# Hybrid layer: convolution and gated state branches, layer norms, feed-forward network

A Trainium2 kernel in Tile, and a series of changes to it. Each change is traced through the code, then its result is given.

The kernel keeps 256 prompt tokens and 32 sample tokens along the free dimension and runs the large weight matrices through one list, `blocks`, of weight blocks. Each block is loaded into a `raw` tile and split by ScalarE and VectorE into F32R parts `hi` and `lo`; `matmuls` then multiplies them with the high and low parts of the activations and accumulates in PSUM tiles of tag "acc". The `evac` functions of a group run at later block indices through `at`, and the generator `side` advances the gate and state work (`gates`, `gdn`) between blocks. After the two branches are merged, `wo_evac` stores the residual, centred and scaled for the first norm, in `dh` and `dl`, and `normal` stores the normalized rows there. Four chunks of `up` and `down` groups then add the feed-forward result into `acc`, except for the last `down` group, which has no `evac`. Tiles of one tag share slots, and the order between engines follows from the recorded accesses to each tile.

## The inputs

The reference program's inputs, by name, type and shape:

~~~text
x_prompt: float32 [1, 256, 2048]
x_sample: float32 [8, 4, 2048]
state_conv_a: float32 [1, 8, 2, 1024]
state_gdn_conv: float32 [1, 8, 3, 3072]
state_gdn: float32 [1, 8, 8, 128, 128]
w_in: float32 [1, 2048, 11280]
conv_a_w: float32 [1, 3, 1024]
gdn_conv_w: float32 [1, 4, 3072]
a_log: float32 [1, 8]
dt_bias: float32 [1, 8]
gdn_norm_w: float32 [1, 128]
w_a_out: float32 [1, 1024, 2048]
w_b_out: float32 [1, 1024, 2048]
w_o: float32 [1, 2048, 2048]
ln1_g: float32 [1, 2048]
ln1_b: float32 [1, 2048]
w_up: float32 [1, 2048, 8192]
w_down: float32 [1, 8192, 2048]
ln2_g: float32 [1, 2048]
ln2_b: float32 [1, 2048]
~~~

## The kernel

This version passes the check below. Parts that the changes do not touch are left out, as marked.

~~~python
from contextlib import ExitStack
import numpy as np
import concourse.bass as bass
import concourse.tile as tile
from concourse import mybir
from concourse._compat import with_exitstack
F32 = mybir.dt.float32
F32R = mybir.dt.float32r
I32 = mybir.dt.int32
AF = mybir.ActivationFunctionType
ALU = mybir.AluOpType
PSUM = bass.MemoryType.PSUM
P = 128
D = 2048
NP_ = 256
NS = 32
NT = NP_ + NS
NX = NT + 2
KT = D // P
H = 8
DFF = 8192
ALPHA = 2.0 ** 0.25
LN_EPS = 1e-5
NORM_EPS = 1e-6
INV_D = 1.0 / D
C_GB, C_GC, C_H, C_Q, C_K, C_V, C_Z, C_BA, C_MA, C_MB = (
    0, 1024, 2048, 3072, 4096, 5120, 6144, 7168, 7184, 9232)
GW = 256
KB = 4
AHEAD = 3
# ... lines 31 to 85 left out
CF, CF_AT, CI, CI_AT = _constants()
@with_exitstack
def hybrid_kernel(ctx: ExitStack, tc: tile.TileContext, A):
    nc = tc.nc
    ctx.enter_context(tc.manual_schedule())
    def pool(name, bufs=1, **kw):
        return ctx.enter_context(tc.tile_pool(name=name, bufs=bufs, **kw))
# ... lines 93 to 100 left out
    def nm(s):
        counter[0] += 1
        return f"{s}{counter[0]}"
    def gtile():
        n = nm("g")
        return gp.tile([P, 512], F32, tag="g", name=n)
    def bc(ap, n):
        sh = list(ap.shape)
        return ap.unsqueeze(len(sh)).to_broadcast(sh + [n])
    def bmid(ap, n):
        sh = list(ap.shape)
        return ap.unsqueeze(1).to_broadcast([sh[0], n] + sh[1:])
    act, dve, pe, gps, sp = nc.scalar, nc.vector, nc.tensor, nc.gpsimd, nc.sync
    def tt(out, a, b, op):
        dve.tensor_tensor(out=out, in0=a, in1=b, op=op)
    def stt(out, a, s, b, o0, o1):
        dve.scalar_tensor_tensor(out=out, in0=a, scalar=s, in1=b, op0=o0, op1=o1)
    MUL, ADD, SUB, MIN, MAX = ALU.mult, ALU.add, ALU.subtract, ALU.min, ALU.max
    w_in = A["w_in"][0]
    blocks = []
    def add_group(W, col0, row0, nk, acts, evac, width=NT, cols=GW):
        kb = KB * GW // cols
        gi = dict(W=W, col0=col0, acts=acts, evac=evac, width=width, cols=cols, kb=kb)
        for j in range(nk // kb):
            blocks.append((gi, row0 + j * kb * P, j * kb, j == 0, j == nk // kb - 1))
# ... lines 126 to 128 left out
    def at(i, f):
        due.setdefault(i, []).append(f)
    def load(i, steps=(), between=()):
# ... lines 132 to 134 left out
        t = wp.tile([P, KB, GW], F32, tag="raw", name=nm("raw"))
# ... lines 136 to 145 left out
    def split_hi(i, step=KB):
        if i < len(blocks):
            his[i] = wp.tile([P, KB, GW], F32R, tag="hi", name=nm("hi"))
            for k in range(0, KB, step):
                act.copy(his[i][:, k:k + step], raw[i][:, k:k + step])
    def split_lo(i, step=KB):
        if i < len(blocks):
            los[i] = wp.tile([P, KB, GW], F32R, tag="lo", name=nm("lo"))
            r = raw[i] if blocks[i][0].get("by_token") else raw.pop(i)
            for k in range(0, KB, step):
                tt(los[i][:, k:k + step], r[:, k:k + step], his[i][:, k:k + step], SUB)
    def matmuls(i):
# ... lines 158 to 161 left out
        if first:
            for m in members:
                m["ps"] = acp.tile([P, 2, 512], F32, tag="acc", name=nm("acc"))
        ps = members[0]["ps"]
        h, l = his.pop(i), los.pop(i)
        ah, al = gi["acts"]()
        n = gi["width"]
        kb = gi["kb"]
        h, l = (u.rearrange("p k c -> p (k c)").rearrange("p (k c) -> p k c", k=kb) for u in (h, l))
        for k in range(kb):
            xh_, xl_ = ah[:, k0 + k, 0:n], al[:, k0 + k, 0:n]
            st = first and k == 0
            en = last and k == kb - 1
            per = gi["cols"] // P // len(members)
            for u, m in enumerate(members):
                ts = [(m["ps"][:, t, 0:n], slice((per * u + t) * P, (per * u + t + 1) * P)) for t in range(per)]
                both = [(o, c, x) for o, c in ts for x in (xh_, xl_)]
                for o, c, x in both[::2] + both[1::2] if i == 0 else both:
                    pe.matmul(o, h[:, k, c], x, start=st and x is xh_, stop=False)
                for o, c in ts:
# ... lines 182 to 184 left out
        if last:
            for n, f in enumerate(gi["evac"]):
                at(i + 1 + n, lambda f=f: f(ps))
    NE, NL = CF_AT["early"], CF_AT["late"]
    cf = cp.tile([P, NE], F32, name="cf")
    ci = cp.tile([P, CI.shape[1]], I32, name="ci")
    ao0 = ap_.tile([P, 2, H, NT], F32, tag="ao", name="ao0").rearrange("p a h t -> p (a h t)")
    cfe = ao0[:, 0:NL - NE]
    ph = {}
    def cst(n):
        a, b = CF_AT[n]
        if a >= NL:
            return ph["late"][:, a - NL:b - NL]
        return cf[:, a:b] if a < NE else cfe[:, a - NE:b - NE]
    def msk(n):
        a, b = CI_AT[n]
        return ci[:, a:b]
    ident = cst("ident")
    ones = cst("ones")
    xh = xp.tile([P, KT, NT], F32R, tag="XH", name="xh")
    xl = xp.tile([P, KT, NT], F32R, tag="XL", name="xl")
    hw = cp.tile([P, 24, 28], F32, name="hw")
    hwa = cp.tile([P, 8, 19], F32, name="hwa")
    lnp = cp.tile([P, 33], F32, name="lnp")
    wbar = ao0[:, NL - NE:NL - NE + 16 * KT].rearrange("p (k c) -> p k c", c=16)
    arow = cp.tile([P, 2, 8], F32, name="arow")
    epsc = cp.tile([P, 3], F32, name="epsc")
    hmr = cp.tile([P, P], F32R, name="hmr")
    sums_d = dp.tile([4, 2, 256], F32, name="sums_d")
    srow_d = dp.tile([2, 4, 32], F32, name="srow_d")
    four_d = [dp.tile([32, 4, 4], F32, name=f"four_d{G}") for G in range(2)]
    half_d = [[dp.tile([8, 16, 64], F32, name=f"half_d{G}{h}") for h in range(2)] for G in range(2)]
    stBA = cp.tile([P, 32, 32], F32, name="stBA")
    stB, stA = stBA[:, 0:24, 0:27], stBA[:, 24:32, 0:18]
    gd = {}
    acts_x = lambda: (xh, xl)
    hooks = {}
    def conv_evac(sec, G, p):
        def piece(t):
            hh = 2 * p + t
            ti = sec * 8 + 4 * G + hh
            tl = {}
            def f(ps):
                w1 = gd["w1"][t]
                pad, cv = w1[:, 0:320], w1[:, 320:640]
                tl["cv"] = cv
                sm = pad[:, 259:315].rearrange("p (b s) -> p b s", s=7)
                act.copy(pad[:, 3:259], ps[:, t, 0:NP_])
                act.copy(sm[:, :, 0:3], hw[:, ti, 0:24].rearrange("p (b j) -> p b j", j=3))
                act.copy(sm[:, :, 3:7], ps[:, t, NP_:NT].rearrange("p (b s) -> p b s", s=4))
                c = cv[:, 0:312]
                act.mul(c, pad[:, 0:312], hw[:, ti, 24:25])
                for j in range(1, 4):
                    stt(c, pad[:, j:j + 312], hw[:, ti, 24 + j:25 + j], c, MUL, ADD)
                act.copy(stB[:, ti, :].rearrange("p (g j) -> p g j", j=3),
                         pad[:, 256:319].rearrange("p (g s) -> p g s", s=7)[:, :, 0:3])
            def f2(ps):
                cv = tl["cv"]
                cs = cv[:, 259:315].rearrange("p (b s) -> p b s", s=7)[:, :, 0:4]
                if sec == 2:
                    act.activation(gd["v", G][:, hh // 2, :, hh % 2, :],
                                   cv[:, 0:NP_].rearrange("p (c x) -> p c x", c=4), AF.Silu)
                    act.activation(gd["vs", G][:, hh], cs, AF.Silu)
                else:
                    side_ = hh % 2 if sec == 1 else 1 - hh % 2
                    act.activation(gd["kq", G][:, hh, :, side_, :],
# ... lines 251 to 254 left out
        def last(ps):
            a1(ps)
            b1(ps)
        def pair(ps):
            a0(ps)
            b0(ps)
# ... lines 261 to 274 left out
    def h_evac(p):
        def f(ps):
            hs = gd["pool"].tile([P, 2, NT], F32, tag="hs", name=nm("hs"))
            act.copy(hs, ps[:, :, 0:NT])
            gd["hs"] = hs
        return [f]
    def gc_evac(p):
        def f(ps):
            pc, cc = (w.rearrange("p (t c) -> p t c", t=2) for w in gd["w1"])
            gd["pc"], gd["cc"] = pc, cc
            hs = gd["hs"]
            if p % 2 == 0:
                gps.memset(pc[:, :, 0:2], 0.0)
            tt(pc[:, :, 2:258], ps[:, :, 0:NP_], hs[:, :, 0:NP_], MUL)
            for t in range(2):
                sm = pc[:, t, 258:306].rearrange("p (b s) -> p b s", s=6)
                act.copy(sm[:, :, 0:2], hwa[:, 2 * p + t, 0:16].rearrange("p (b j) -> p b j", j=2))
                tt(sm[:, :, 2:6], ps[:, t, NP_:NT].rearrange("p (b s) -> p b s", s=4),
                   hs[:, t, NP_:NT].rearrange("p (b s) -> p b s", s=4), MUL)
# ... lines 294 to 304 left out
    def gb_evac(p):
        def f(ps):
            cc = gd["cc"]
            tt(gd["ao"][:, 0, 2 * p:2 * p + 2, 0:NP_], ps[:, :, 0:NP_], cc[:, :, 0:NP_], MUL)
            for t in range(2):
                tt(gd["ao"][:, 0, 2 * p + t, NP_:NT].rearrange("p (b s) -> p b s", s=4),
                   ps[:, t, NP_:NT].rearrange("p (b s) -> p b s", s=4),
                   cc[:, t, 258:306].rearrange("p (b s) -> p b s", s=6)[:, :, 0:4], MUL)
            if p == 1:
                for w in gd["w1"]:
                    gps.memset(w[:, 0:3], 0.0)
        return [f]
    mark["conv"] = len(blocks)
    for p in range(4):
        if p == 2:
            kqv_groups(1)
        add_group(w_in, C_H + GW * p, 0, KT, acts_x, h_evac(p))
        add_group(w_in, C_GC + GW * p, 0, KT, acts_x, gc_evac(p))
        add_group(w_in, C_GB + GW * p, 0, KT, acts_x, gb_evac(p))
    def z_evac(p):
        def f(ps):
            sz = gd["pool"].tile([P, 2, NT], F32, tag="hs", name=nm("sz"))
            act.activation(sz, ps[:, :, 0:NT], AF.Silu)
            o = gd["ao"][:, 1, 2 * p:2 * p + 2, :]
            stt(o, sz, lnp[:, 32:33], o, MUL, MUL)
        idle = lambda ps: None
        return [idle, idle, idle, f] if p == 2 else [f]
    mark["z"] = len(blocks)
    for p in range(4):
        add_group(w_in, C_Z + GW * p, 0, KT, acts_x, z_evac(p))
    mark["merge"] = len(blocks)
    def sig_evac(ps):
        sg = ph["pool"].tile([P, 2, NT], F32, tag="sg", name=nm("sg"), bufs=2)
        act.activation(sg, ps[:, :, 0:NT], AF.Sigmoid)
        ph["sg"] = sg
    def ya_evac(p):
        def f(ps):
            tt(ph["mg"][:, 2 * p:2 * p + 2, :], ps[:, :, 0:NT], ph["sg"], MUL)
        return [f]
    def yb_evac(p):
        def f(ps):
            if p == 0:
                ph["mh"] = ph["pool"].tile([P, KT, NT], F32R, tag="R1", name="mh")
                ph["ml"] = ph["pool"].tile([P, KT, NT], F32R, tag="R2", name="ml")
            s = slice(2 * p, 2 * p + 2)
            t = ph["pool"].tile([P, 2, NT], F32, tag="yt", name=nm("yt"), bufs=2)
            tt(t, ps[:, :, 0:NT], ph["sg"], MUL)
            tt(t, t, ph["mg"][:, s, :], ADD)
            act.copy(ph["mh"][:, s, :], t)
            tt(ph["ml"][:, s, :], t, ph["mh"][:, s, :], SUB)
        return [f]
    for p in range(8):
        add_group(w_in, C_MA + GW * p, 0, KT, acts_x, [sig_evac])
        add_group(A["w_a_out"][0], GW * p, 0, 8, lambda: (ph["ah"], ph["al"]), ya_evac(p))
    for p in range(8):
        add_group(w_in, C_MB + GW * p, 0, KT, acts_x, [sig_evac])
        add_group(A["w_b_out"][0], GW * p, 0, 8, lambda: (ph["oh"], ph["ol"]), yb_evac(p))
    def wo_evac(p):
        q = slice(2 * p, 2 * p + 2)
        def resid(ps):
            pl = ph["pool"]
            if p == 0:
                ph["dl"] = pl.tile([P, KT, NX], F32R, tag="R3", name="dl")
                ph["dh"] = pl.tile([P, KT, NX], F32R, tag="R4", name="dh")
                t = ap_.tile([P, 2, H, NT], F32, tag="ao", name="lns").rearrange("p a h t -> p (a h) t")
                ph["qa"], ph["da"], ph["c"] = t[:, 0:2], t[:, 2:4], t[:, 4]
                ph["ln"] = [t[:, 5 + u] for u in range(4)]
                dh, dl = ph["dh"], ph["dl"]
                gbc = lnp[:, 0:32].rearrange("p (a k) -> p k a", a=2)
                act.copy(hmr, ones)
                act.copy(dh[:, :, NT:NX], gbc)
                tt(dl[:, :, NT:NX], gbc, dh[:, :, NT:NX], SUB)
            ph["s"] = pl.tile([P, 2, NT], F32, tag="yt", name=nm("s"), bufs=2)
            dd = ph["s"]
            stt(dd, xh[:, q, :], ALPHA, ps[:, :, 0:NT], MUL, ADD)
            stt(dd, xl[:, q, :], ALPHA, dd, MUL, ADD)
            if p:
                tt(dd, dd, bmid(ph["c"], 2), SUB)
        def centre(ps):
            tt(ph["c"], ph["s"][:, 0, :], ph["s"][:, 1, :], ADD)
            ph["chl"] = high_low(ph["c"], "sg")
        def shift(ps):
            cps = gtile()
            dd = ph["s"]
            row_sums(cps[:, 0:NT], ph["chl"])
            act.mul(ph["c"], cps[:, 0:NT], 1.0 / 256)
            tt(dd, dd, bmid(ph["c"], 2), SUB)
        def scaled(ps):
            dd, qa, da = ph["s"], ph["qa"], ph["da"]
            sd = ph["pool"].tile([P, 2, NT], F32, tag="sg", name=nm("sd"), bufs=2)
            for u in range(2):
                k = 2 * p + u
                dve.tensor_scalar(out=sd[:, u, :], in0=dd[:, u, :], scalar1=lnp[:, k:k + 1], scalar2=None, op0=MUL)
            act.copy(ph["dh"][:, q, 0:NT], sd)
            tt(ph["dl"][:, q, 0:NT], sd, ph["dh"][:, q, 0:NT], SUB)
        def sums(ps):
            dd, qa, da = ph["s"], ph["qa"], ph["da"]
            if p == 0:
                act.activation(qa, dd, AF.Square)
                act.copy(da, dd)
            else:
                s2 = ph["pool"].tile([P, 2, NT], F32, tag="sg", name=nm("sq"), bufs=2)
                act.activation(s2, dd, AF.Square)
                tt(da, da, dd, ADD)
                tt(qa, qa, s2, ADD)
        def both(*fs):
            def f(ps):
                for g in fs:
                    g(ps)
            return f
        if p == 0:
            return [resid, centre, lambda ps: None, shift, both(scaled, sums)]
        if p < 7:
            return [resid, both(scaled, sums)]
        return [both(resid, scaled, sums), halve, lambda ps: None, lambda ps: None, norms]
    def high_low(src, tag):
        t = ph["pool"].tile([P, 2, NT], F32R, tag=tag, name=nm("hl"), bufs=2)
        act.copy(t[:, 0], src)
        tt(t[:, 1], src, t[:, 0], SUB)
        return t
    def row_sums(out, hl):
        for u in range(2):
            pe.matmul(out, hmr, hl[:, u], start=(u == 0), stop=(u == 1))
    def halve(ps):
        for u, tag in (("da", "yt"), ("qa", "sg")):
            t = ph[u]
            tt(t[:, 0, :], t[:, 0, :], t[:, 1, :], ADD)
            ph[u + "hl"] = high_low(t[:, 0, :], tag)
    def norms(ps):
# ... lines 434 to 437 left out
        act.mul(dm, s1[:, 0:NT], INV_D)
        tt(va, dm, dm, MUL)
        stt(va, s2[:, 0:NT], INV_D, va, MUL, SUB)
        act.activation(va, va, AF.Sqrt, bias=epsc[:, 0:1])
        dve.reciprocal(out=av, in_=va)
        stt(nb, dm, -1.0, av, MUL, MUL)
        ph["acc"] = ph["pool"].tile([P, KT, NT], F32, tag="R1", name="acc")
    def normal(p):
        tl = {}
        q = slice(2 * p, 2 * p + 2)
        def f():
            _, _, av, nb = ph["ln"]
            t = ph["pool"].tile([P, 2, NT], F32, tag="yt", name=nm("x1"), bufs=2)
            tt(t, ph["dh"][:, q, 0:NT], ph["dl"][:, q, 0:NT], ADD)
            tt(t, t, bmid(av, 2), MUL)
            for u in range(2):
                k = 2 * p + u
                stt(t[:, u, :], nb, lnp[:, k:k + 1], t[:, u, :], MUL, ADD)
            tl["t"] = t
        def f2():
            t = tl["t"]
            for u in range(2):
                k = 2 * p + u
                act.activation(t[:, u, :], t[:, u, :], AF.Identity, bias=lnp[:, 16 + k:17 + k])
            act.mul(ph["acc"][:, q, :], t, ALPHA)
        def f3():
            t, h = tl["t"], ph["dh"][:, q, 0:NT]
            act.copy(h, t)
            tt(ph["dl"][:, q, 0:NT], t, h, SUB)
        return f, f2, f3
    for p in range(8):
        add_group(A["w_o"][0], GW * p, 0, KT, lambda: (ph["mh"], ph["ml"]), wo_evac(p))
    def up_evac(c, p):
        tl = {}
        def f(ps):
            pl = ph["pool"]
            _, _, av, nb = ph["ln"]
            if p == 0:
                ph["hh"] = xp.tile([P, KT, NT], F32R, tag="XH", name=nm("hh"))
                ph["hl"] = xp.tile([P, KT, NT], F32R, tag="XL", name=nm("hl"))
            s = slice(2 * p, 2 * p + 2)
            r = pl.tile([P, 2, NT], F32, tag="sg", name=nm("r"), bufs=2)
            q = pl.tile([P, 2, NT], F32, tag="yt", name=nm("r2"), bufs=2)
            tl["q"] = q
            if c:
                act.activation(r, ps[:, :, 0:NT], AF.Relu)
                tt(q, r, r, MUL)
                return
            w = pl.tile([P, 2, 2], F32, tag="w2", name=nm("w2"), bufs=2)
            act.copy(w, ps[:, :, NT:NX])
            tt(q, ps[:, :, 0:NT], bmid(av, 2), MUL)
            for u in range(2):
                stt(q[:, u, :], nb, w[:, u, 0:1], q[:, u, :], MUL, ADD)
                act.activation(r[:, u, :], q[:, u, :], AF.Relu, bias=w[:, u, 1:2])
            tt(q, r, r, MUL)
        def f2(ps):
            s = slice(2 * p, 2 * p + 2)
            act.copy(ph["hh"][:, s, :], tl["q"])
            tt(ph["hl"][:, s, :], tl["q"], ph["hh"][:, s, :], SUB)
        return [f, f2]
    def down_evac(c, p):
        def f(ps):
            a = ph["acc"][:, 2 * p:2 * p + 2, :]
            tt(a, a, ps[:, :, 0:NT], ADD)
        if c == 3:
            idle = lambda ps: None
            if p == 0:
                return [f, idle, lambda ps: out_tiles(p)]
            if p in (2, 5):
                u = p // 3
                return [f, lambda ps: out_tiles(p), lambda ps: block_stats(u, range(4)),
                        lambda ps: (block_stats(u, range(4, 8)), block_rows(u), block_moves(u, (0, 1)))] + (
                            [idle] * (3 * u)) + [lambda ps: block_moves(u, (2, 3))]
# ... lines 511 to 515 left out
    def tail_consts():
        g3 = ph["pool"].tile([P, KT, NT], F32, tag="R2", name="g3").rearrange("p k t -> p (k t)")
# ... lines 518 to 521 left out
    def tail_tiles():
        pl = ph["pool"]
        g4 = pl.tile([P, D + 512], F32R, tag="R4", name="g4")
        ph["m5"], ph["st5"] = g4[0:6, 0:D], [g4[0:6, D + P * b:D + P * b + P] for b in range(2)]
        r5 = pl.tile([P, KT * NX], F32, tag="R3", name="r5")
# ... lines 527 to 538 left out
        for t, n in (("gs", "ln2_g"), ("bs", "ln2_b")):
            ph[t] = pl.tile([P, 2, NT], F32, tag="sg", name=t, bufs=2).rearrange("p a t -> p (a t)")[:, 0:512]
# ... lines 541 to 553 left out
    def turned(k):
        if k == 0:
            ph["Y"] = ap_.tile([P, 2, D], F32, tag="ao", name="Y")
# ... lines 557 to 560 left out
    def out_tiles(p):
        for u in range(2):
            turned(2 * p + u)
    def block_stats(u, js):
        for j in js:
            dve.bn_stats(out=ph["bt"][:, u, j, :], in_=ph["tb"][:, :, 32 * j:32 * j + 32])
# ... lines 567 to 578 left out
    def sample_copy(w):
        act.copy(ph["cs"][:, w * P:w * P + P].rearrange("p (j t) -> p j t", j=4), ph["acc"][:, w::4, NP_:NT])
    def sample_turn(w0, first):
        for w in (w0, w0 + 1):
            pe.matmul(ph["sg2"][:, w * P:w * P + P], ph["cs"][:, w * P:w * P + P], ident,
                      start=not first or w == w0, stop=not first, is_transpose=True)
    def sample_stats(u):
        dve.bn_stats(out=ph["bns"][:, u, :], in_=ph["sg2"][:, 256 * u:256 * u + 256])
    def sample_sum():
        hs = ph["pool"].tile([P, 2, NT], F32, tag="yt", name="hs32", bufs=2)
# ... lines 589 to 592 left out
    def sample_products():
# ... lines 594 to 598 left out
        ph["s4"] = ph["pool"].tile([P, 2, NT], F32, tag="yt", name="s4", bufs=2)[:, 0, 0:256]
        act.copy(ph["s4"], s4[:, 0:256])
    def late_tiles(ps):
# ... lines 602 to 613 left out
        act.copy(ph["Y"][:, 1, 1536:1792], g[:, 0:256])
    def sample_means(step):
        sm = ph["sm"]
        mq, mr = sm[0:32, 20:22], sm[:, 22:24]
# ... lines 618 to 638 left out
    def first_tokens(i, k0):
        kept.append((his.pop(i), los.pop(i)))
        a = ph["acc"]
        if k0 == 0:
            ph["T0"] = acp.tile([P, 2, 512], F32, tag="acc", name=nm("acc"))[:, 0]
# ... lines 644 to 652 left out
    def final():
# ... lines 654 to 656 left out
        T1 = acp.tile([P, 2, 512], F32, tag="acc", name=nm("acc"))[:, 0, 0:256]
# ... lines 658 to 661 left out
        def out(b, n, queue=sp, c=None):
            c = c or slice(512 * n, 512 * n + 512)
            queue.dma_start(A["y_prompt"][0, b * P:(b + 1) * P, c], Y[:, b, c])
        def centred(b, c, src):
            stt(Y[:, b, c], src, sm[:, 2 * b:2 * b + 1], g2[:, c], SUB, MUL)
        def finish_unit(b, n, offset=None):
            c = slice(512 * n, 512 * n + 512)
            stt(Y[:, b, c], Y[:, b, c], sm[:, 6 + b:7 + b], b2[:, c] if offset is None else offset, MUL, ADD)
            out(b, n)
        def own(n):
            c = slice(512 * n, 512 * n + 512)
            centred(0, c, Y[:, 0, c])
        def root(b):
            act.activation(sm[:, 2 * b + 1:2 * b + 2], sm[:, 2 * b + 1:2 * b + 2], AF.Sqrt, bias=epsc[:, 0:1])
        R = ph["pool"].tile([P, 2, 6], F32R, tag="mv", name="R")
        def high(b, mv):
            act.copy(R[:, b].rearrange("p (q s) -> p q s", q=2)[:, :, 0:2], bc(mv, 2))
        def low(b, mv):
            R4 = R[:, b].rearrange("p (q s) -> p q s", q=2)
            tt(R4[:, :, 2], mv, R4[:, :, 0], SUB)
        def to_rows(b):
            pr = gtile()
            pe.transpose(pr[0:6, 0:P], R[:, b].bitcast(F32), ident)
            act.copy(ph["st5"][b], pr[0:6, 0:P])
        def rank(w, b, n, start):
            pe.matmul(w, ph["st5"][b], ph["m5"][:, 512 * n:512 * n + 512], start=start, stop=True)
# ... lines 688 to 705 left out
        w = gtile()
        rank(w, 0, 0, True)
        products(T1, 1, 3, range(4))
        own(2)
# ... lines 710 to 712 left out
        for n, w in enumerate(ws):
            for k in range(4):
                pe.matmul(w[:, P * k:P * k + P], a[:, 4 * n + k, P:NP_], ident, start=(k == 0), stop=False,
                          is_transpose=True)
        dve.bn_stats(out=fin[:, 1, 3:9], in_=T1)
        dve.bn_aggr(out=sm[:, 2:4], in_=fin[:, 1])
        root(1)
        mv = sm[:, 2:4]
        high(1, mv)
        centred(1, slice(1792, D), T1)
        low(1, mv)
        dve.reciprocal(out=sm[:, 7:8], in_=sm[:, 3:4])
        for c in (slice(1792, D), slice(1536, 1792)):
            if c.start == 1536:
                centred(1, c, Y[:, 1, c])
# ... lines 728 to 730 left out
        for n in (0, 2, 1):
            c = slice(512 * n, 512 * n + 512)
            rank(ws[n], 1, n, False)
            if n == 2:
                dve.tensor_scalar(out=Y[:, 1, c], in0=ws[n], scalar1=sm[:, 7:8], scalar2=None, op0=MUL)
            else:
                act.mul(Y[:, 1, c], ws[n], sm[:, 7:8])
            out(1, n, act if n == 1 else sp)
    mark["up"] = len(blocks)
    for c in range(4):
        for p in range(8):
            add_group(A["w_up"][0], 2048 * c + GW * p, 0, KT, lambda: (ph["dh"], ph["dl"]), up_evac(c, p),
                      NT if c else NX)
        mark["down", c] = len(blocks)
        if c == 3:
            mark["down3"] = len(blocks)
        acts_h = lambda: (ph["hh"], ph["hl"])
        for p in range(8 if c < 3 else 7):
            add_group(A["w_down"][0], GW * p, 2048 * c, KT, acts_h, down_evac(c, p))
    mark["end"] = len(blocks)
    add_group(A["w_down"][0], D - 2 * P, 3 * 2048, KT, acts_h, [])
    blocks[-1][0]["by_token"] = True
    gps.memset(ident, 0.0)
    gps.affine_select(out=ident, in_=ident, compare_op=ALU.not_equal, fill=1.0, base=0, pattern=[[-1, P]],
                      channel_multiplier=1)
    tx_cm = tc.tile_pool(name="tx", bufs=1)
    tx = tx_cm.__enter__()
    warm = tx.tile([P, P], mybir.dt.bfloat16, name="warm")
    dve.memset(warm, 0.0)
    wps = gtile()
    def warm_up(n, u=4):
        for _ in range(n):
            pe.matmul(wps.rearrange("p (u c) -> p u c", u=4)[:, 0:u], warm, bmid(warm, u), start=True, stop=True)
    warm_up(5)
    xr = [tx.tile([P, 2, 512], F32, name=f"xr{i}") for i in range(4)]
    xs4 = tx.tile([P, 512], F32, name="xs4")
    xpr = A["x_prompt"][0].rearrange("(b p) f -> p b f", p=P)
    xsr = A["x_sample"].rearrange("b t (c j p) -> c (b t) j p", j=4, p=P)
    xtb, xm = (tx.tile([P, 1024], F32, name=n) for n in ("xtb", "xm"))
    hwr = tx.tile([112, 768], F32, name="hwr")
    har = tx.tile([76, 256], F32, name="har")
    lnr = tx.tile([33, P], F32, name="lnr")
    raw[0] = wp.tile([P, KB, GW], F32, tag="raw", name=nm("raw"))
    def x_first(a, b):
        sp.dma_start(xr[0][:, :, a:b], xpr[:, :, a:b])
    def x_sample_in(c, queue=sp):
        queue.dma_start(xs4[:, c * P:c * P + P], xsr[c])
    def w_first(k, a=0, b=2, queue=sp):
        queue.dma_start(raw[0][:, 2 * k + a:2 * k + b, :],
                        w_in[k * P:k * P + P, C_K + GW * a:C_K + GW * b].rearrange("p (u c) -> p u c", c=GW))
    x_first(0, 128)
    x_sample_in(0, act)
# ... lines 783 to 807 left out
    def x_sample(i):
# ... lines 809 to 812 left out
        def out(copy=act.copy):
            copy(xv, gv)
            tt(xw, gv, xv, SUB)
        return out
    def x_steps(i, n=2):
        def prompt(u):
            gs = [gtile().rearrange("p (k t) -> p k t", k=2) for _ in range(0, 2, n)]
            def turn(k, b):
                c = (2 * u + k) * P
                o = gs[k // n][:, k % n, b * P:(b + 1) * P]
                return lambda: pe.transpose(o, xr[i][:, b, c:c + P], ident)
            def out(k):
                def f(copy=act.copy):
                    ks = slice(4 * i + 2 * u + k, 4 * i + 2 * u + k + n)
                    gv = gs[k // n][:, 0:n]
                    copy(xh[:, ks, 0:NP_], gv)
                    tt(xl[:, ks, 0:NP_], gv, xh[:, ks, 0:NP_], SUB)
                return f
            return [turn(k, b) for k in range(2) for b in range(2)], [out(k) for k in range(0, 2, n)]
        return lambda: prompt(0), lambda: prompt(1)
    def x_fill(i):
        def step(u):
            def f():
                turns, out = x_steps(i)[u]()
                for g in turns + out:
                    g()
            return f
        return step(0), lambda: x_sample(i)(), step(1)
    def x_turn():
        dve.transpose(out=xtb, in_=xr[3].rearrange("p b c -> p (b c)"))
    def x_moves(copy, ns):
        src = xtb.rearrange("p (b k j r) -> p j b k r", b=2, k=4, j=4)
        dst = xm.rearrange("p (k b w r) -> p w b k r", k=4, b=2, w=4)
        for n in ns:
            w, j = n // 4, n % 4
            copy(dst[32 * j:32 * j + 32, w], src[32 * w:32 * w + 32, j])
    def x_last():
        for k in (0, 2):
            ks, xv = slice(12 + k, 14 + k), xm.rearrange("p (k t) -> p k t", k=4)[:, k:k + 2]
            act.copy(xh[:, ks, 0:NP_], xv)
            tt(xl[:, ks, 0:NP_], xv, xh[:, ks, 0:NP_], SUB)
    def hist_tiles():
        g = gtile()
# ... lines 856 to 866 left out
        act.copy(hv[:, 4:6], g2[:, 0:224].rearrange("p (u c g) -> p u g c", u=2, g=4))
        act.copy(hwa.rearrange("p (g u) c -> p u g c", u=2),
                 g2[:, 224:376].rearrange("p (u c g) -> p u g c", u=2, g=4))
        act.copy(lnp, g2[:, 376:409])
    G_ = {}
    def gates(first):
        xs0 = gd["pool"].tile([P, 12 * NT + KT * 32], F32, tag="S0", name="xf0")
        xf = (xs0[:, 0:12 * NT].rearrange("p (k t) -> p k t", k=12), gd["pool"].tile([P, 4, NT], F32, tag="b4", name="xf1"))
        wba = xs0[:, 12 * NT:].rearrange("p (k c) -> p k c", k=KT)
        for u in range(4):
            ks = slice(4 * u, 4 * u + 4)
            tt(xf[0][:, ks] if u < 3 else xf[1], xh[:, ks, 0:NT], xl[:, ks, 0:NT], ADD)
            yield
        for u in range(2):
# ... lines 881 to 883 left out
        for k in range(KT):
            w = k % 4
            pe.matmul(gb[32 * w:32 * w + 32, 0:NT], wba[:, k, :], xf[0][:, k] if k < 12 else xf[1][:, k - 12],
                      start=k < 4, stop=k >= KT - 4)
        yield
        ba = gd["pool"].tile([P, 2, NT], F32, tag="hs", name="ba")[:, 0, :]
        act.copy(ba, gb[:, 0:NT])
        yield
        gt = gtile()
        for t, c in enumerate((0, 128, 160)):
            pe.transpose(gt[:, t * P:t * P + P], ba[:, c:c + P], ident)
        bs = cp.tile([P, 3, 16], F32, name="bs")
        dve.tensor_reduce(out=bs, in_=gt[:, 0:3 * P].rearrange("p (t w d c) -> p t d c w", t=3, w=4, d=2)[:, :, 0],
                          axis=mybir.AxisListType.X, op=ADD)
        yield
        be = cp.tile([P, 3, 2, 8], F32, name="be")
        beta, g = be[:, :, 0, :], be[:, :, 1, :]
        act.activation(beta, bs[:, :, 0:8], AF.Sigmoid)
        u = cp.tile([P, 3, 8], F32, name="gu")
        e = cp.tile([P, 3, 8], F32, name="ge")
        w = cp.tile([P, 3, 8], F32, name="gw")
        ea = cp.tile([P, 8], F32, name="gea")
        tt(u, bs[:, :, 8:16], bmid(arow[:, 1, :], 3), ADD)
        stt(e, u, -1.0, u, MUL, MIN)
        act.activation(e, e, AF.Exp)
        act.activation(ea, arow[:, 0, :], AF.Exp)
        dve.tensor_scalar(out=w, in0=e, scalar1=1.0, scalar2=None, op0=ADD)
        stt(e, w, 1.0, e, SUB, SUB)
        act.activation(w, w, AF.Ln)
        tt(w, w, e, SUB)
        stt(w, u, 0.0, w, MAX, ADD)
        stt(g, w, -1.0, bmid(ea, 3), MUL, MUL)
        gg = cp.tile([P, 96], F32, name="gg")
# ... lines 917 to 919 left out
        by_row = cp.tile([P, P], F32, name="by_row")
        gps.memset(by_row, 0.0)
        st2 = cp.tile([P, 2, 32], F32, name="st2")
# ... lines 923 to 926 left out
        sb = cp.tile([P, 2, 8], F32, name="gsb")
# ... lines 928 to 935 left out
        gp_ = g[:, 0:2, :]
        pe.matmul(q[:, 0:16], cst("lcum"), gp_, start=True, stop=True)
        pe.matmul(q[:, 16:32], cst("lrem"), gp_, start=True, stop=True)
        pe.matmul(q[:, 32:128], ones, gg, start=True, stop=True)
# ... lines 940 to 942 left out
        gq = cp.tile([16, P], F32, name="gq")
        ge = cp.tile([P, 96], F32, name="gexp")
        qt = cp.tile([P, 6, 2, 8], F32, name="qt")
# ... lines 946 to 954 left out
        gpt = cp.tile([P, 6, 4, 4], F32, name="gpt")
        gsw = cp.tile([P, 4, 4], F32, name="gsw")
# ... lines 957 to 966 left out
        s4 = cp.tile([P, 4, 8], F32, name="s4")
# ... lines 968 to 972 left out
        sx = cp.tile([P, 4, 2], F32, name="sx")
# ... lines 974 to 986 left out
        G_["s_row"] = cp.tile([P, 2, P], F32, name="srow")
        yield
    def gdn(G):
# ... lines 990 to 993 left out
        S0 = pl.tile([P, 4, 8, P], F32, tag="S0", name=nm("S0"))
        def states_in(hh, queue=gps):
            queue.dma_start(S0[:, hh], A["state_gdn"][0, :, 4 * G + hh].rearrange("b d e -> d b e"))
        def T(shape, tag):
            return pl.tile(shape, F32, tag=tag, name=nm(tag))
        def qc(ap):
            return ap.rearrange("p c r -> p (c r)")
# ... lines 1001 to 1019 left out
        def turn(hh):
            dve.transpose(out=kt[:, hh], in_=kq[:, hh].rearrange("p c s x -> p (c s x)"))
        def square(hh):
            act.activation(s2[hh % 2].rearrange("p (c x) -> p c x", c=4),
                           kt[:, hh].rearrange("p (c s x) -> p s c x", c=4, s=2)[:, 1 - hh % 2], AF.Square)
        def total(hh):
            dve.tensor_reduce(out=part[:, hh], in_=s2[hh % 2].rearrange("p (n e) -> p n e", e=32),
                              axis=mybir.AxisListType.X, op=ADD)
# ... lines 1028 to 1030 left out
        def move_k(copy, a, b):
            for i in range(4):
                copy(kdec[64 * a + 32 * b:64 * a + 32 * b + 32, :, :, 32 * i:32 * i + 32],
                     ktv[32 * i:32 * i + 32, a, a, b])
        def move_sums(s):
            for b in range(2):
                for i in range(4):
                    gps.tensor_copy(red4[64 * s + 32 * b:64 * s + 32 * b + 32, i].rearrange("p (c r) -> p c r", r=2),
                                    ptv[32 * i:32 * i + 32, 1 - s, b])
# ... lines 1040 to 1069 left out
        E = T([P, 4, 2, 64], "E")
# ... lines 1071 to 1116 left out
        mats = pl.tile([P, 2, 512], F32, tag="vml", name=nm("mats"))
# ... lines 1118 to 1138 left out
        def move_v(j):
            for w in range(4):
                (gps.tensor_copy if w % 2 else act.copy)(v[32 * w:32 * w + 32, :, :, 32 * j:32 * j + 32],
                                                         vtv[32 * j:32 * j + 32, :, :, w])
# ... lines 1143 to 1146 left out
        def spread_kq(a):
            for u in range(2):
                gps.tensor_copy(kqx[:, a, :, :, 16 * u:16 * u + 4], kqs[:, u, :, 4 * a:4 * a + 4, :])
# ... lines 1150 to 1158 left out
        def pairs(out, a, b):
            for q in range(8):
                for w in range(4):
                    r = slice(32 * w, 32 * w + 32)
                    pe.matmul(out[r, q * 32:q * 32 + 32], a(r, q, w), b[r, q, :], start=True, stop=True)
# ... lines 1164 to 1239 left out
        kr3 = pl.tile([P, 4, P], F32R, tag="kr3", name=nm("kr3"))
        hl = pl.tile([P, 2, P], F32R, tag="kr2", name=nm("hl"))
        def quarters(out, src, side_):
            act.copy(hl[:, 0], src)
            tt(hl[:, 1], src, hl[:, 0], SUB)
# ... lines 1245 to 1254 left out
        def sample():
# ... lines 1256 to 1288 left out
            v3 = pl.tile([P, 4, P], F32R, tag="U", name=nm("v3"))
# ... lines 1290 to 1296 left out
            def spread(hh):
                if hh < 4:
                    vm[hh] = pl.tile([P, 8, P], F32R, tag=("vmh", "vml")[hh % 2], name=nm("vm"))
# ... lines 1300 to 1321 left out
        def store(hh):
            gps.dma_start(A["new_gdn_sample"][0, :, 4 * G + hh].rearrange("b d e -> d b e"), S0[:, hh])
# ... lines 1324 to 1331 left out
        S = T([P, 4, P], "E")
# ... lines 1333 to 1395 left out
        for w in range(4):
            for j in range(4):
                h = 4 * G + 1 - w // 2
                ao = gd["ao"][32 * j:32 * j + 32, 1, h:4 * G + 4:2, 0:NP_].rearrange("p r (c t x) -> p t r c x", c=4, t=2)
                (gps.tensor_copy if j % 2 else act.copy)(ao[:, w % 2], otv[32 * w:32 * w + 32, j])
            if w == 1:
                yield
        yield
        pt = gtile()
        pe.transpose(pt[:, 0:P], osm, ident)
        act.copy(gd["ao"][:, 1, hs, NP_:NT], pt[:, 0:P].rearrange("p (h t) -> p h t", h=4))
        if G:
            act.activation(so, so, AF.Silu)
        yield
    def states_out(t0, t1, npr, n, tag, prompt, sample):
        st = gd["pool"].tile([P, t1 - t0, 32], F32, tag=tag, name=nm("st"))
# ... lines 1412 to 1414 left out
        for i in range(4):
            for dst, r0, r1 in ((prompt, 0, npr), (sample.rearrange("b j c -> (b j) c"), npr, n)):
                gps.dma_start(dst.rearrange("r (t i c) -> i r t c", i=4, c=32)[i], st[32 * i + r0:32 * i + r1])
    def side():
        first = gdn(0)
        yield from gates(first)
        for G in range(2):
            while cur[0] < mark["kqv", G] + 20 or aux:
                yield
            yield from first if G == 0 else gdn(G)
    cur = [0]
    aux = []
    steps = x_steps(0, 1)
    t0, o0 = steps[0]()
    his[0] = wp.tile([P, KB, GW], F32R, tag="hi", name=nm("hi"))
    los[0] = wp.tile([P, KB, GW], F32R, tag="lo", name=nm("lo"))
    t, h0, l0 = raw.pop(0), his[0], los[0]
    def split_first(k):
        for u in (2 * k, 2 * k + 1):
            act.copy(h0[:, u], t[:, u])
            tt(l0[:, u], t[:, u], h0[:, u], SUB)
    def turns(ts):
        for g in ts:
            g()
    def second_tile():
        turns(t0[2:4])
        o0[1]()
        split_first(1)
    def second_half():
        t1, o1 = steps[1]()
        turns(t1)
        for f in o1:
            f()
    idle = lambda: None
    turns(t0[0:2])
    xs_out = x_sample(0)
# ... lines 1451 to 1454 left out
    xs_out()
    tt(l0[:, 0], t[:, 0], h0[:, 0], SUB)
    act.copy(h0[:, 1], t[:, 1])
    tt(l0[:, 1], t[:, 1], h0[:, 1], SUB)
    fill.extend([idle, second_tile, idle, second_half])
    rest = [lambda: sp.dma_start(cf[:, 128:], A["cf"][:, 128:NE]),
            lambda: sp.dma_start(cfe, A["cf"][:, NE:NL]),
            lambda: sp.dma_start(wbar, w_in[:, C_BA:C_BA + 16].rearrange("(k p) c -> p k c", p=P)),
            lambda: (sp.dma_start(ci, A["ci"]),
                     sp.dma_start(arow[:, 0, :], A["a_log"].to_broadcast([P, 8])),
                     sp.dma_start(arow[:, 1, :], A["dt_bias"].to_broadcast([P, 8])))]
# ... lines 1466 to 1472 left out
    for i in range(len(blocks)):
# ... lines 1474 to 1487 left out
        if i == 7:
            tx_cm.__exit__(None, None, None)
            gcm = tc.tile_pool(name="gdn", bufs=1)
            gpool = gcm.__enter__()
            gd["pool"] = gpool
            gd["w1"] = [gpool.tile([P, 640], F32, tag=f"w1{u}", name=f"w1{u}") for u in range(2)]
# ... lines 1494 to 1496 left out
            for G in range(2):
                gd["kq", G] = gpool.tile([P, 4, 4, 2, 64], F32, tag="kq", name=f"kq{G}", bufs=2)
                gd["kqs", G] = gpool.tile([P, 2, 4, 8, 4], F32, tag="kqs", name=f"kqs{G}", bufs=2)
                gd["v", G] = gpool.tile([P, 2, 4, 2, 64], F32, tag="vf", name=f"vf{G}")
                gd["vs", G] = gpool.tile([P, 4, 8, 4], F32, tag="vfs", name=f"vfs{G}")
        if i > 7 and sgen:
            if i == mark["merge"]:
                for _ in sgen:
                    pass
                sgen = None
            else:
                next(sgen, None)
                if aux and next(aux[0], aux) is aux:
# ... lines 1510 to 1514 left out
            if i == mark["conv"] + 1:
                gd["ao"] = ap_.tile([P, 2, H, NT], F32, tag="ao", name="ao")
# ... lines 1517 to 1521 left out
        if late:
            split_lo(i + ahead)
        if i == mark["merge"]:
            gcm.__exit__(None, None, None)
            p3 = pool("p3")
            ph["pool"] = p3
            r1 = p3.tile([P, KT, NT], F32R, tag="R1", name="ahl")
            r4 = p3.tile([P, KT, NX], F32R, tag="R4", name="ohl")
            ph["mg"] = p3.tile([P, KT, NX], F32, tag="R3", name="mg")[:, :, 0:NT]
            def halves(key, r, src):
                for q in range(2):
                    s = slice(4 * q, 4 * q + 4)
                    s8 = slice(8 + 4 * q, 12 + 4 * q)
                    act.copy(r[:, s, 0:NT], src[:, s, :])
                    tt(r[:, s8, 0:NT], src[:, s, :], r[:, s, 0:NT], SUB)
                ph[key + "h"], ph[key + "l"] = r[:, 0:8, :], r[:, 8:16, :]
            halves("a", r1, gd["ao"][:, 0])
            at(i + 9, lambda: halves("o", r4, gd["ao"][:, 1]))
        if i == mark["down3"]:
            tail_tiles()
        if i == mark["down3"] - 60:
            tail_consts()
# ... lines 1544 to 1550 left out
        if i < 6:
            for u, step in {0: ((1, 2),), 1: ((2, 1), (3, KB))}.get(i, ((i + 2, KB),)):
                split_hi(u, step)
                split_lo(u, step)
        if i == 2:
            x_turn()
# ... lines 1557 to 1568 left out
_INS = ['x_prompt', 'x_sample', 'state_conv_a', 'state_gdn_conv', 'state_gdn', 'w_in', 'conv_a_w', 'gdn_conv_w',
        'a_log', 'dt_bias', 'gdn_norm_w', 'w_a_out', 'w_b_out', 'w_o', 'ln1_g', 'ln1_b', 'w_up', 'w_down',
        'ln2_g', 'ln2_b']
_OUTS = [('y_prompt', (1, 256, 2048)), ('y_sample', (8, 4, 2048)), ('new_conv_a_prompt', (1, 1, 2, 1024)),
# ... lines 1573 to 1575 left out
def kernel(**inputs):
    import concourse.bacc as _bacc
    from concourse.bass_utils import run_bass_kernel_spmd as _run
    nc = _bacc.Bacc("TRN2", target_bir_lowering=False, num_devices=1)
    arrays, aps = {}, {}
    given = {n: np.ascontiguousarray(inputs[n]) for n in _INS}
    given["cf"], given["ci"] = CF, CI
    for name, a in given.items():
        arrays[f"in_{name}_dram"] = a
        aps[name] = nc.dram_tensor(f"in_{name}_dram", a.shape, mybir.dt.from_np(a.dtype), kind="ExternalInput").ap()
    for i, (name, shape) in enumerate(_OUTS):
        aps[name] = nc.dram_tensor(f"out_{i}_dram", shape, F32, kind="ExternalOutput").ap()
# ... lines 1588 to 1592 left out
~~~

## The check

Each version is built for the chip and then run in the instruction-level simulator with its race detector on. The run must end, and the outputs must be finite and agree with the reference within bounds. A version can fail by a data race (a PSUM bank conflict among them), a semaphore race, a deadlock, NaN or inf, wrong values, a read of memory that it has not written, or a refusal by the build. The simulator fills memory that was never written with NaN and refuses most reads of bytes that still belong to an earlier tile. Tile gives a tile its slot at its first write; tiles of one tag take their slots in the order in which the code first writes them, while other ready work may be reordered; a deadlock over slots is found when the kernel is built.

## Change 1, to the kernel above

~~~diff
--- before.py
+++ after.py
@@ -870,6 +870,15 @@
         act.copy(lnp, g2[:, 376:409])
     G_ = {}
     def gates(first):
+        big = gd["pool"].tile([P, 512], F32, tag="kr3", name="big")
+        small = gd["pool"].tile([P, 256], F32, tag="kr2", name="small")
+        def part(t, a, *sh):
+            n = 1
+            for d in sh:
+                n *= d
+            names = "abc"[:len(sh)]
+            v = t[:, a:a + n]
+            return v.rearrange(f"p ({' '.join(names)}) -> p {' '.join(names)}", **{c: d for c, d in zip(names, sh)}) if len(sh) > 1 else v
         xs0 = gd["pool"].tile([P, 12 * NT + KT * 32], F32, tag="S0", name="xf0")
         xf = (xs0[:, 0:12 * NT].rearrange("p (k t) -> p k t", k=12), gd["pool"].tile([P, 4, NT], F32, tag="b4", name="xf1"))
         wba = xs0[:, 12 * NT:].rearrange("p (k c) -> p k c", k=KT)
@@ -892,7 +901,7 @@
         gt = gtile()
         for t, c in enumerate((0, 128, 160)):
             pe.transpose(gt[:, t * P:t * P + P], ba[:, c:c + P], ident)
-        bs = cp.tile([P, 3, 16], F32, name="bs")
+        bs = part(small, 0, 3, 16)
         dve.tensor_reduce(out=bs, in_=gt[:, 0:3 * P].rearrange("p (t w d c) -> p t d c w", t=3, w=4, d=2)[:, :, 0],
                           axis=mybir.AxisListType.X, op=ADD)
         yield
~~~

The change has `gates` take tiles `big` and `small` under tags "kr3" and "kr2", adds a helper `part`, and makes `bs` a view of `small` instead of a `cp` tile. Two things are to be checked: whether every access of `bs` can finish before `gdn` first writes `hl` under tag "kr2", and whether `big`, which no line shown writes, leaves tag "kr3" usable for `kr3`.

`small` is `[P, 256]` F32, 1024 bytes per partition, the size of `hl`, which is `[P, 2, P]` F32R; the pool is opened with `bufs=1`. `part(small, 0, 3, 16)` is columns 0 to 47. `dve.tensor_reduce` fills all 48, since its input view has t = 3 and 16 values of c, summed over w = 4. The Sigmoid into `beta` reads `bs[:, :, 0:8]` and `tt(u, bs[:, :, 8:16], ...)` reads the rest; both results go to `cp` tiles. Between the reduce and these reads stands one `yield`, which hands control past `side`; no step of `first` is taken there. The reads need `bs` and `arow`, nothing of `hl`. So `act.copy(hl[:, 0], src)` waits for a release whose accesses all complete without it.

`big` is a name that the diff introduces, on a single line that only calls `tile`. A slot is taken at a first write, so `big` takes none. Its 512 × 4 = 2048 bytes equal the 4 × 128 × 4 of `kr3`, so the tag keeps its size and its one slot serves `kr3`.

Verdict: it passes the check.

Result: the version passed the check.

## Change 2, to the kernel above

This one passes the check and is taken as given; later changes start from it.

~~~diff
--- before.py
+++ after.py
@@ -202,6 +202,7 @@
     ident = cst("ident")
     ones = cst("ones")
     xh = xp.tile([P, KT, NT], F32R, tag="XH", name="xh")
+    xp.tile([P, 32], F32, tag="gap", name="xgap")
     xl = xp.tile([P, KT, NT], F32R, tag="XL", name="xl")
     hw = cp.tile([P, 24, 28], F32, name="hw")
     hwa = cp.tile([P, 8, 19], F32, name="hwa")
@@ -344,7 +345,7 @@
     def yb_evac(p):
         def f(ps):
             if p == 0:
-                ph["mh"] = ph["pool"].tile([P, KT, NT], F32R, tag="R1", name="mh")
+                ph["mh"] = rows(ph["pool"].tile([P, KT * NX], F32R, tag="R1", name="mh"))
                 ph["ml"] = ph["pool"].tile([P, KT, NT], F32R, tag="R2", name="ml")
             s = slice(2 * p, 2 * p + 2)
             t = ph["pool"].tile([P, 2, NT], F32, tag="yt", name=nm("yt"), bufs=2)
@@ -359,13 +360,16 @@
     for p in range(8):
         add_group(w_in, C_MB + GW * p, 0, KT, acts_x, [sig_evac])
         add_group(A["w_b_out"][0], GW * p, 0, 8, lambda: (ph["oh"], ph["ol"]), yb_evac(p))
+    def rows(t):
+        return t[:, 0:KT * NT].rearrange("p (k t) -> p k t", t=NT)
     def wo_evac(p):
         q = slice(2 * p, 2 * p + 2)
         def resid(ps):
             pl = ph["pool"]
             if p == 0:
-                ph["dl"] = pl.tile([P, KT, NX], F32R, tag="R3", name="dl")
-                ph["dh"] = pl.tile([P, KT, NX], F32R, tag="R4", name="dh")
+                for u, tag in (("l", "R3"), ("h", "R4")):
+                    t = pl.tile([P, KT * NX], F32R, tag=tag, name="d" + u)
+                    ph["d" + u], ph["n" + u] = t.rearrange("p (k t) -> p k t", t=NX), rows(t)
                 t = ap_.tile([P, 2, H, NT], F32, tag="ao", name="lns").rearrange("p a h t -> p (a h) t")
                 ph["qa"], ph["da"], ph["c"] = t[:, 0:2], t[:, 2:4], t[:, 4]
                 ph["ln"] = [t[:, 5 + u] for u in range(4)]
@@ -441,7 +445,7 @@
         act.activation(va, va, AF.Sqrt, bias=epsc[:, 0:1])
         dve.reciprocal(out=av, in_=va)
         stt(nb, dm, -1.0, av, MUL, MUL)
-        ph["acc"] = ph["pool"].tile([P, KT, NT], F32, tag="R1", name="acc")
+        ph["acc"] = rows(ph["pool"].tile([P, KT * NX], F32, tag="R1", name="acc"))
     def normal(p):
         tl = {}
         q = slice(2 * p, 2 * p + 2)
@@ -461,9 +465,9 @@
                 act.activation(t[:, u, :], t[:, u, :], AF.Identity, bias=lnp[:, 16 + k:17 + k])
             act.mul(ph["acc"][:, q, :], t, ALPHA)
         def f3():
-            t, h = tl["t"], ph["dh"][:, q, 0:NT]
+            t, h = tl["t"], ph["nh"][:, q, :]
             act.copy(h, t)
-            tt(ph["dl"][:, q, 0:NT], t, h, SUB)
+            tt(ph["nl"][:, q, :], t, h, SUB)
         return f, f2, f3
     for p in range(8):
         add_group(A["w_o"][0], GW * p, 0, KT, lambda: (ph["mh"], ph["ml"]), wo_evac(p))
@@ -739,7 +743,7 @@
     mark["up"] = len(blocks)
     for c in range(4):
         for p in range(8):
-            add_group(A["w_up"][0], 2048 * c + GW * p, 0, KT, lambda: (ph["dh"], ph["dl"]), up_evac(c, p),
+            add_group(A["w_up"][0], 2048 * c + GW * p, 0, KT, lambda c=c: (ph["nh"], ph["nl"]) if c else (ph["dh"], ph["dl"]), up_evac(c, p),
                       NT if c else NX)
         mark["down", c] = len(blocks)
         if c == 3:
@@ -1427,6 +1431,7 @@
     steps = x_steps(0, 1)
     t0, o0 = steps[0]()
     his[0] = wp.tile([P, KB, GW], F32R, tag="hi", name=nm("hi"))
+    wp.tile([P, 16], F32, tag="gap", name="wgap", bufs=1)
     los[0] = wp.tile([P, KB, GW], F32R, tag="lo", name=nm("lo"))
     t, h0, l0 = raw.pop(0), his[0], los[0]
     def split_first(k):
@@ -1525,16 +1530,17 @@
             gcm.__exit__(None, None, None)
             p3 = pool("p3")
             ph["pool"] = p3
-            r1 = p3.tile([P, KT, NT], F32R, tag="R1", name="ahl")
-            r4 = p3.tile([P, KT, NX], F32R, tag="R4", name="ohl")
+            r1 = p3.tile([P, KT * NX], F32R, tag="R1", name="ahl")
+            r4 = p3.tile([P, KT * NX], F32R, tag="R4", name="ohl")
             ph["mg"] = p3.tile([P, KT, NX], F32, tag="R3", name="mg")[:, :, 0:NT]
             def halves(key, r, src):
+                n, o = 8 * NT, 8 * NT + 32
+                hi, lo = (r[:, u:u + n].rearrange("p (k t) -> p k t", t=NT) for u in (0, o))
                 for q in range(2):
                     s = slice(4 * q, 4 * q + 4)
-                    s8 = slice(8 + 4 * q, 12 + 4 * q)
-                    act.copy(r[:, s, 0:NT], src[:, s, :])
-                    tt(r[:, s8, 0:NT], src[:, s, :], r[:, s, 0:NT], SUB)
-                ph[key + "h"], ph[key + "l"] = r[:, 0:8, :], r[:, 8:16, :]
+                    act.copy(hi[:, s, :], src[:, s, :])
+                    tt(lo[:, s, :], src[:, s, :], hi[:, s, :], SUB)
+                ph[key + "h"], ph[key + "l"] = hi, lo
             halves("a", r1, gd["ao"][:, 0])
             at(i + 9, lambda: halves("o", r4, gd["ao"][:, 1]))
         if i == mark["down3"]:
~~~

## Change 3, on top of change 2

~~~diff
--- before.py
+++ after.py
@@ -465,9 +465,9 @@
                 act.activation(t[:, u, :], t[:, u, :], AF.Identity, bias=lnp[:, 16 + k:17 + k])
             act.mul(ph["acc"][:, q, :], t, ALPHA)
         def f3():
-            t, h = tl["t"], ph["nh"][:, q, :]
+            t, h = tl["t"], ph["dh"][:, q, 0:NT]
             act.copy(h, t)
-            tt(ph["nl"][:, q, :], t, h, SUB)
+            tt(ph["dl"][:, q, 0:NT], t, h, SUB)
         return f, f2, f3
     for p in range(8):
         add_group(A["w_o"][0], GW * p, 0, KT, lambda: (ph["mh"], ph["ml"]), wo_evac(p))
~~~

The change makes `f3` in `normal` write its results through `dh` and `dl` with row pitch NX instead of through `nh` and `nl`. Two things are to be checked: whether the `up` groups with nonzero `c` find each row of `nh` and `nl` at the bytes `f3` wrote, and whether every `f3` write follows the `c == 0` matmuls that read `dh` and `dl`.

`dh` and `nh` are two views of one tile of KT * NX = 4640 columns. `dh` starts row k at 290k; `nh`, made by `rows(t)`, starts it at 288k. `f3` now stores row k at columns 290k to 290k + 287. For c = 1, 2 and 3 the lambda returns `(ph["nh"], ph["nl"])`, and `matmuls` takes `ah[:, k0 + k, 0:n]` with n = 288, which is columns 288k to 288k + 287. Only row 0 agrees. In row 15 the read starts at 4320 and the stored row at 4350: positions 0 to 27 hold tokens 260 to 287 of row 14, positions 28 and 29 its two `NT:NX` columns, and position 30 holds token 0. `dl` and `nl` differ alike, so one contraction over 16 rows mixes different tokens.

The stores name rows 2p and 2p + 1 of the `dh` and `dl` that the `c == 0` groups read, and the diff moves no call. No timing of those stores turns 290k into 288k. Three of four chunks feed wrong `hh` and `hl` into `acc`, so `y_prompt` and `y_sample` are finite but wrong.

Verdict: it gives wrong values.

Result: the version gave wrong values.

~~~text
output 0 (1, 256, 2048): relative error 9.241e-01 (under 2e-2 is asked for); farthest at (0, 234, 269): 8.069095611572266 for -26.881027221679688
output 1 (8, 4, 2048): relative error 9.256e-01 (under 2e-2 is asked for); farthest at (2, 0, 1297): 13.647387504577637 for -22.6709041595459
output 2 (1, 1, 2, 1024): relative error 5.857e-07 (under 2e-2 is asked for); farthest at (0, 0, 0, 555): -2.1413791179656982 for -2.141380786895752
output 3 (1, 1, 3, 3072): relative error 4.385e-07 (under 2e-2 is asked for); farthest at (0, 0, 0, 1926): 0.16306044161319733 for 0.16305851936340332
output 4 (1, 1, 8, 128, 128): relative error 2.815e-06 (under 2e-2 is asked for); farthest at (0, 0, 4, 40, 106): 0.3176373541355133 for 0.3176344037055969
[cut]
~~~

## Change 4, on top of change 2

~~~diff
--- before.py
+++ after.py
@@ -743,7 +743,7 @@
     mark["up"] = len(blocks)
     for c in range(4):
         for p in range(8):
-            add_group(A["w_up"][0], 2048 * c + GW * p, 0, KT, lambda c=c: (ph["nh"], ph["nl"]) if c else (ph["dh"], ph["dl"]), up_evac(c, p),
+            add_group(A["w_up"][0], 2048 * c + GW * p, 0, KT, lambda: (ph["dh"], ph["dl"]), up_evac(c, p),
                       NT if c else NX)
         mark["down", c] = len(blocks)
         if c == 3:
~~~

The change makes the `up` groups read `dh` and `dl` for every `c`, where before those with nonzero `c` read `nh` and `nl`. Two things are to be checked: whether `dh` and `dl`, with row pitch NX, present the rows that `f3` wrote through `nh` and `nl`, and whether all `f3` writes fall between the `c == 0` matmuls and those of the next `c`.

`f3` stores row k through `nh` at columns 288k to 288k + 287 of the shared 4640-column tile. The `up` groups now return `(ph["dh"], ph["dl"])` for every `c`, and `matmuls` reads row k at columns 290k to 290k + 287, since `width` is NT = 288 for nonzero `c`. Position t of row k therefore holds token t + 2k of that row, and, for k below 15, past token 287 the first tokens of row k + 1. Only row 0 agrees. `nh` ends at column 4607, while row 15 of `dh` is read from 4350 to 4637: its positions 258 to 287 still hold what `scaled` stored, before the norm. `dl` and `nl` differ alike.

For the order, take either case. A matmul of c = 1 that follows the stores reads these shifted rows. One that precedes them reads unnormalized rows, and `up_evac` for nonzero `c` applies `AF.Relu` to `ps`, squares the result and returns, without `av` or `nb`. Both cases give a wrong `hh`, whose products `down_evac` adds into `acc`. `y_prompt` and `y_sample` come out wrong.

Verdict: it gives wrong values.

Result: the version gave wrong values.

~~~text
output 0 (1, 256, 2048): relative error 9.234e-01 (under 2e-2 is asked for); farthest at (0, 91, 1457): -14.923515319824219 for 24.412397384643555
output 1 (8, 4, 2048): relative error 1.000e+00 (under 2e-2 is asked for); farthest at (1, 3, 1942): 22.074077606201172 for -15.479483604431152
output 2 (1, 1, 2, 1024): relative error 5.857e-07 (under 2e-2 is asked for); farthest at (0, 0, 0, 555): -2.1413791179656982 for -2.141380786895752
output 3 (1, 1, 3, 3072): relative error 4.385e-07 (under 2e-2 is asked for); farthest at (0, 0, 0, 1926): 0.16306044161319733 for 0.16305851936340332
output 4 (1, 1, 8, 128, 128): relative error 2.815e-06 (under 2e-2 is asked for); farthest at (0, 0, 4, 40, 106): 0.3176373541355133 for 0.3176344037055969
[cut]
~~~
